# A change to a kernel

A Trainium2 kernel in Tile. Each change is traced through the code before it is run; then its result is given, and at the end why.

## The inputs

From the reference program:

~~~python
D_MODEL = 1024
BATCH = 1
SEQ = 256
DEPTH = 1
HEAD_DIM = 64
A_Q_HEADS = 8
A_KV_HEADS = 2
A_GROUP = A_Q_HEADS // A_KV_HEADS
B_HEADS = 4
B_V_DIM = 2 * HEAD_DIM
A_Q = A_Q_HEADS * HEAD_DIM
A_KV = A_KV_HEADS * HEAD_DIM
B_QK = B_HEADS * 2 * HEAD_DIM
B_V = B_HEADS * B_V_DIM
MIX_WIDTH = A_Q + B_V
IN_WIDTH = A_Q + 2 * A_KV + 2 * B_QK + B_V
D_FF = 4 * D_MODEL
GRID_W = 64
ROPE_THETA = 10000.0
REL_BUCKETS = 32
REL_MAX_DIST = 128
Q_BLOCK = 128
EPS = 1e-6
D_FF_2 = 2816
MLSTM_HEADS = 4
MLSTM_DQK = 128
MLSTM_DV = 256
MLSTM_CHUNK = 64
CONV_WIDTH = 4
FOX_HEADS = 16
FOX_DH = 64
FOX_BLOCK = 128
N_MOD = 9
MLSTM_QK = MLSTM_HEADS * MLSTM_DQK
MLSTM_V = MLSTM_HEADS * MLSTM_DV
FOX_W = FOX_HEADS * FOX_DH
MIX_SPLITS = (MLSTM_QK, MLSTM_QK, MLSTM_V, MLSTM_V, MLSTM_HEADS, MLSTM_HEADS, FOX_W, FOX_W, FOX_W, FOX_HEADS, D_MODEL, D_MODEL)
MIX_WIDTH_2 = 2 * MLSTM_QK + 2 * MLSTM_V + 2 * MLSTM_HEADS + 3 * FOX_W + FOX_HEADS + 2 * D_MODEL
def setup_inputs(seed=0):
    out = dict(first_inputs(seed))
    for name, value in second_inputs(seed + 1).items():
        if name != "x":
            out[name + "_2"] = value
    return out
def setup_inputs(seed=0):
    import zlib
    import numpy as np
    out = dict(_drawn_inputs(seed))
    spreads = {}
    factors = {'a_q_norm_g': 8.0,
     'a_k_norm_g': 8.0,
     'lambda_k1': 187.904,
     'lambda_q2': 7.536,
     'lambda_k2': 8.0,
     'b_ada_2': 6.011,
     'ffn1_norm_g_2': 8.0,
     'mix_norm_g_2': 8.0,
     'conv_w_2': 19.656,
     'conv_b_2': 200.0,
     'mlstm_norm_g_2': 55.491,
     'fox_q_norm_g_2': 8.0,
     'fox_k_norm_g_2': 8.0,
     'ffn2_norm_g_2': 8.0,
     'lambda_q1': 64.0}
    for name, (base, spread) in spreads.items():
        noise = np.random.default_rng([zlib.crc32(name.encode()), seed]).standard_normal(out[name].shape)
        drawn = base * np.exp(spread * noise) if base else spread * noise
        out[name] = __import__('jax').numpy.asarray(drawn.astype(out[name].dtype))
    for name, factor in factors.items():
        out[name] = (out[name] * factor).astype(out[name].dtype)
    return out
~~~

## The kernel

This version passes the check below. Parts that the changes do not touch are left out, as marked.

~~~python
import math
from collections import deque
from contextlib import ExitStack
import numpy as np
import concourse.bass as bass
import concourse.tile as tile
from concourse import bass_isa, mybir
from concourse._compat import with_exitstack
F32 = mybir.dt.float32
F32R = mybir.dt.float32r
BF16 = mybir.dt.bfloat16
AF = mybir.ActivationFunctionType
ALU = mybir.AluOpType
AX = mybir.AxisListType.X
PSUM = bass.MemoryType.PSUM
EPS = 1e-6
NEG = -3.0e38
P = 128
D = 1024
S = 256
FF1 = 4096
FF2 = 2816
LAM0 = 0.8 - 0.6 * math.exp(0.0)
def constants():
    inv = (1.0 / (np.float32(10000.0) ** (np.arange(0, 32, 2, dtype=np.float32) / np.float32(32)))).astype(np.float32)
    pos = np.arange(S)
    ang = [(p.astype(np.float32)[:, None] * inv[None, :]).astype(np.float32) for p in (pos // 64, pos % 64)]
    cos, sin = [np.cos(a) for a in ang], [np.sin(a) for a in ang]
    rope_c = np.concatenate([cos[0], cos[0], cos[1], cos[1]], axis=1).astype(np.float32)
    rope_s = np.concatenate([-sin[0], sin[0], -sin[1], sin[1]], axis=1).astype(np.float32)
    rel = np.arange(-255, 257)
    n = np.abs(rel)
    bucket = np.where(n < 8, n, 8 + sum((n >= t).astype(int) for t in (12, 16, 23, 32, 46, 64, 91))) + 16 * (rel > 0)
    onehot = np.zeros((32, 512), np.float32)
    onehot[bucket, np.arange(512)] = 1.0
    i = np.arange(P)
    ident = np.eye(P, dtype=np.float32)
    tri = (i[:, None] <= i[None, :]).astype(np.float32)
    mask_q = np.where(i[None, :] > i[:, None], NEG, 0.0).astype(np.float32)
    sel = np.zeros((P, 32), np.float32)
    for part in range(3):
        for h in range(16):
            sel[32 * part + h, h] = 1.0
            sel[32 * part + h, 16 + h] = -1.0
    packed = np.concatenate([tri, mask_q, np.ascontiguousarray(mask_q.T), sel], axis=1)
    rope = np.concatenate([rope_c[:P], rope_c[P:], rope_s[:P], rope_s[P:]], axis=1)
    return {"ident": ident, "packed": np.ascontiguousarray(packed), "rope": np.ascontiguousarray(rope), "onehot": onehot}
C_TRI, C_MQ, C_MT, C_SEL, C_WIDTH = 0, 128, 256, 384, 416
C_RC, C_RS = 0, 128
class Stream:
    RAW, HL = 4, 6
    def __init__(self, nc, pool):
        self.nc, self.pool = nc, pool
        self.items = []
        self.raw = {}
        self.out = {}
        self.n_load = self.n_split = 0
        self.live = 0
    def add(self, w, k, c0, n, use=None):
        self.items.append((w, k, c0, n, use))
        return len(self.items) - 1
    def load_to(self, i):
        while self.n_load < min(i, len(self.items)):
            w, k, c0, n, _ = self.items[self.n_load]
            r = self.pool.tile([P, 2, 512], F32, tag="raw", name=f"raw{self.n_load}", bufs=self.RAW)
            self.nc.sync.dma_start(r[:, :, :n], w[k * P : (k + 2) * P, c0 : c0 + n].rearrange("(k p) c -> p k c", p=P))
            self.raw[self.n_load] = r
            self.n_load += 1
    def split_to(self, i):
        nc = self.nc
        while self.n_split < min(i, len(self.items)):
            j = self.n_split
            w, k, c0, n, use = self.items[j]
            if use is None and self.live == self.HL:
                break
            self.load_to(j + self.RAW)
            r = self.raw.pop(j)
            if use is not None:
                use(r, k, c0, n)
            else:
                hi = self.pool.tile([P, 2, 512], F32R, tag="hi", name=f"hi{j}", bufs=self.HL)
                lo = self.pool.tile([P, 2, 512], F32R, tag="lo", name=f"lo{j}", bufs=self.HL)
                nc.scalar.activation(hi[:, :, :n], r[:, :, :n], AF.Copy)
                nc.vector.tensor_tensor(lo[:, :, :n], r[:, :, :n], hi[:, :, :n].bitcast(F32), ALU.subtract)
                self.out[j] = (hi, lo)
                self.live += 1
            self.n_split += 1
        self.load_to(self.n_split + self.RAW)
    def need(self, items):
        self.split_to(items[-1] + 1)
        assert self.n_split > items[-1]
    def done(self, items):
        for i in items:
            del self.out[i]
            self.live -= 1
@with_exitstack
def body(ctx: ExitStack, tc: tile.TileContext, a: dict, out: bass.AP, stop: str = ""):
    nc = tc.nc
    W = {k: v[0] for k, v in a.items() if k not in ("ident", "packed", "rope", "onehot", "rel_bias")}
    const = ctx.enter_context(tc.tile_pool(name="const", bufs=1))
    wp = ctx.enter_context(tc.tile_pool(name="wp", bufs=1))
    big = ctx.enter_context(tc.tile_pool(name="big", bufs=10))
    modp = ctx.enter_context(tc.tile_pool(name="modp", bufs=4))
    scr = ctx.enter_context(tc.tile_pool(name="scr", bufs=3))
    sml = ctx.enter_context(tc.tile_pool(name="sml", bufs=4))
    pacc = ctx.enter_context(tc.tile_pool(name="pacc", bufs=4, space=PSUM))
    paux = ctx.enter_context(tc.tile_pool(name="paux", bufs=4, space=PSUM))
    dram = ctx.enter_context(tc.tile_pool(name="dram", bufs=1, space=bass.MemoryType.DRAM))
    phase = ExitStack()
    ph = phase.enter_context(tc.tile_pool(name="phase1", bufs=1))
    def acc():
        return pacc.tile([P, 512], F32, tag="acc", name="acc")
    def aux(dt=F32):
        return paux.tile([P, 512], dt, tag="aux", name="aux")
    def bigt(shape, dt=F32, name="big"):
        return big.tile(shape, dt, tag="big", name=name)
    def s512(name="s512", bufs=7):
        return scr.tile([P, 512], F32, tag="s512", name=name, bufs=bufs)
    def small(n, name="small"):
        return sml.tile([P, n], F32, tag=f"small{n}", name=name, bufs=6)
    x = const.tile([P, 2, D], F32, name="x")
    nc.sync.dma_start(x[:, 0, :], W["x"][0:P, :])
    ident = const.tile([P, P], F32, name="ident")
    def bcast(name):
        g = modp.tile([P, D], F32, tag="gB", name=name, bufs=1)
        nc.sync.dma_start(g, W[name].partition_broadcast(P))
        return g
    g_attn = bcast("attn_norm_g")
    nc.sync.dma_start(ident, a["ident"])
    st = Stream(nc, wp)
    def chunk_items(w, k0, k1, c0, n):
        return [st.add(w, k, c0, n) for k in range(k0, k1, 2)]
    mha = const.tile([P, 16], F32, name="mha")
    nc.vector.memset(mha, -0.5)
    def rsq(out_, in_, n):
        nc.gpsimd.tensor_tensor(out_, in_, mha[:, :n], ALU.pow)
    def block(ps, xh, xl, k0, items, t, n, first, last):
        nk = 2 * len(items)
        for i, it in enumerate(items):
            hi, lo = st.out[it]
            for j in range(2):
                k = k0 + 2 * i + j
                h, l = xh(k, t), xl(k, t)
                f = first and i == 0 and j == 0
                z = last and 2 * i + j == nk - 1
                nc.tensor.matmul(ps[:, :n], h, hi[:, j, :n], start=f, stop=False)
                nc.tensor.matmul(ps[:, :n], h, lo[:, j, :n], start=False, stop=False)
                nc.tensor.matmul(ps[:, :n], l, hi[:, j, :n], start=False, stop=z)
        if t == 1:
            st.done(items)
    def views(xh, xl):
        return (lambda k, t: xh[:, k, t * P : (t + 1) * P]), (lambda k, t: xl[:, k, t * P : (t + 1) * P])
    later = deque()
    def flush(keep=0):
        while len(later) > keep:
            later.popleft()()
    def chunk(xv, items, n, evac, ahead=4):
        st.need(items)
        for t in range(2):
            ps = acc()
            if t == 0:
                st.split_to(items[-1] + 1 + ahead)
            half = (len(items) + 1) // 2
            block(ps, *xv, 0, items[:half], t, n, True, False)
            yield
            block(ps, *xv, 2 * half, items[half:], t, n, False, True)
            flush()
            evac(t, ps)
            yield
    def opening(xv, i0, n0, ev0, i1, n1, ev1):
        st.need(i0)
        norms[0]()
        p00 = acc()
        block(p00, *xv, 0, i0, 0, n0, True, True)
        ev0(0, p00)
        st.split_to(i1[1] + 1)
        p10 = acc()
        block(p10, *xv, 0, i1[:2], 0, n1, True, False)
        norms[1]()
        p01 = acc()
        block(p01, *xv, 0, i0, 1, n0, True, True)
        flush()
        ev0(1, p01)
        st.need(i1)
        block(p10, *xv, 4, i1[2:], 0, n1, False, True)
        flush()
        ev1(0, p10)
        st.split_to(i1[-1] + 3)
        p11 = acc()
        block(p11, *xv, 0, i1, 1, n1, True, True)
        flush()
        ev1(1, p11)
        st.split_to(i1[-1] + 5)
    def run(g):
        for _ in g:
            pass
    filler = deque()
    def fill(n=1):
        for _ in range(n):
            while filler:
                try:
                    next(filler[0])
                    break
                except StopIteration:
                    filler.popleft()
    def drain():
        while filler:
            fill()
    def to_hl(src, xh, xl, k0, t, nb=4, g=None):
        ps = aux()
        for b in range(nb):
            nc.tensor.transpose(ps[:, b * P : (b + 1) * P], src[:, b * P : (b + 1) * P], ident)
        v = ps[:, : nb * P].rearrange("p (b q) -> p b q", q=P)
        dh = xh[:, k0 : k0 + nb, t * P : (t + 1) * P]
        dl = xl[:, k0 : k0 + nb, t * P : (t + 1) * P]
        if g is None:
            nc.scalar.activation(dh, v, AF.Copy)
            nc.vector.tensor_tensor(dl, v, dh.bitcast(F32), ALU.subtract)
        else:
            nc.scalar.activation(dh, v, AF.Identity, bias=0.0, scale=g)
            nc.vector.scalar_tensor_tensor(dl, v, g, dh.bitcast(F32), ALU.mult, ALU.subtract)
    ssq = {}
    def sumsq(t, half):
        if half == 0:
            ssq[t] = small(2, "ssq")
        junk = s512("junk")
        nc.scalar.activation(junk, x[:, t, half * 512 : (half + 1) * 512], AF.Square, scale=1.0 / 32.0, accum_out=ssq[t][:, half : half + 1])
    def rstd_of(t):
        v = small(1, "var")
        nc.vector.tensor_scalar(v, ssq[t][:, 0:1], ssq[t][:, 1:2], EPS, ALU.add, ALU.add)
        r = small(1, "rstd")
        rsq(r, v, 1)
        return r
    def xnorm(t, g, sh, xh, xl):
        r = rstd_of(t)
        us = []
        for half in range(2):
            c = slice(half * 512, (half + 1) * 512)
            u = s512("u")
            nc.vector.scalar_tensor_tensor(u, x[:, t, c], r, g[:, c], ALU.mult, ALU.mult)
            if sh is not None:
                nc.vector.tensor_tensor(u, u, sh[:, c], ALU.add)
            us.append(u)
        def pe():
            for half in range(2):
                to_hl(us[half], xh, xl, 4 * half, t)
        return pe
    def head_norm(src, nh, hd, dst, bufs=4):
        n = nh * hd
        sq = s512("sq")
        nc.scalar.activation(sq[:, :n], src, AF.Square, scale=1.0 / math.sqrt(hd))
        m = small(8, "ms")
        nc.vector.tensor_reduce(m[:, :nh], sq[:, :n].rearrange("p (h d) -> p h d", d=hd), AX, ALU.add)
        nc.vector.tensor_scalar(m[:, :nh], m[:, :nh], EPS, None, ALU.add)
        r = small(8, "rs")
        rsq(r[:, :nh], m[:, :nh], nh)
        nc.vector.tensor_tensor(
            dst.rearrange("p (h d) -> p h d", d=hd),
            src.rearrange("p (h d) -> p h d", d=hd),
            r[:, :nh].unsqueeze(2).to_broadcast([P, nh, hd]),
            ALU.mult,
        )
    w_in = W["w_in"]
    mod = {}
    accs = {}
    def ada_items(m):
        def use(r, k, c0, n):
            o = c0 - m * D
            if k == 0 and o == 0:
                accs[m] = modp.tile([P, D], F32, tag="mod", name=f"macc{m}")
                nc.gpsimd.memset(accs[m], 0.0)
                nc.sync.dma_start(accs[m][0:1, :], W["b_ada_2"][m * D : (m + 1) * D].unsqueeze(0))
            for j in range(2):
                v = accs[m][:, o : o + n]
                nc.vector.scalar_tensor_tensor(v, r[:, j, :n], sc[:, k + j : k + j + 1], v, ALU.mult, ALU.add)
            if k == 6 and o + n == D:
                mod[m] = modp.tile([P, D], F32, tag="mod", name=f"mod{m}")
                nc.gpsimd.partition_all_reduce(mod[m], accs[m], P, bass_isa.ReduceOp.add)
                if m % 3 == 1:
                    g = bcast(("ffn1_norm_g_2", "mix_norm_g_2", "ffn2_norm_g_2")[m // 3])
                    nc.vector.scalar_tensor_tensor(mod[m], mod[m], 1.0, g, ALU.add, ALU.mult)
        return [(W["w_ada_2"], k, m * D + o, 512, use) for k in range(0, 8, 2) for o in (0, 512)]
    def add_ada(lst, n):
        for _ in range(n):
            if lst:
                st.add(*lst.pop(0))
    ada = ada_items(0) + ada_items(1) + ada_items(2)
    it_kava = chunk_items(w_in, 0, 8, 512, 256)
    it_qa = chunk_items(w_in, 0, 8, 0, 512)
    add_ada(ada, 1)
    it_kb = chunk_items(w_in, 0, 8, 1280, 512)
    add_ada(ada, 1)
    it_qb = chunk_items(w_in, 0, 8, 768, 512)
    add_ada(ada, 1)
    it_vb = chunk_items(w_in, 0, 8, 1792, 512)
    add_ada(ada, 1)
    it_wo = []
    for kh in (0, 4):
        it_wo.append([chunk_items(W["w_out"], kh, kh + 4, n * 512, 512) for n in range(2)])
        add_ada(ada, 1)
    def down_items(w, groups, last, ada, share):
        its = []
        for n in range(2):
            its.append([])
            for i, (k0, k1) in enumerate(groups):
                its[n].append((k0, chunk_items(w, k0, k1, n * 512, 512)))
                add_ada(ada, share[n] * (i + 1) // len(groups) - share[n] * i // len(groups))
        return its, (last[0], [chunk_items(w, *last, n * 512, 512) for n in range(2)])
    def ffn_items(w_i, w_o, ada):
        its = []
        for c in range(6):
            n = 512 if c < 5 else 256
            ia = chunk_items(w_i, 0, 8, c * 512, n)
            add_ada(ada, 1)
            ib = chunk_items(w_i, 0, 8, FF2 + c * 512, n)
            add_ada(ada, 1)
            its.append((ia, ib, n))
        ito = down_items(w_o, ((0, 8), (8, 16)), (16, 22), ada, (4, 4))
        return its, ito
    it_up = []
    for c in range(8):
        it_up.append(chunk_items(W["w_up"], 0, 8, c * 512, 512))
        add_ada(ada, 1 + (c % 4 == 3))
    it_dn = down_items(W["w_down"], ((0, 8), (8, 16), (16, 26)), (26, 32), ada, (5, 3))
    it_f1i, it_f1o = ffn_items(W["ffn1_w_in_2"], W["ffn1_w_out_2"], ada_items(3) + ada_items(4))
    ada = ada_items(5) + ada_items(6) + ada_items(7)
    it_mix = {}
    for nm, c0, cs in (
        ("vm", 1024, 2), ("qm", 0, 1), ("km", 512, 1), ("qf", 3080, 2), ("kf", 4104, 2), ("vf", 5128, 2),
        ("om", 2048, 2), ("gb", 7192, 2), ("ga", 6168, 2),
    ):
        it_mix[nm] = []
        for c in range(cs):
            it_mix[nm].append(chunk_items(W["w_mix_2"], 0, 8, c0 + c * 512, 512))
            add_ada(ada, 1 + (c == 1))
    it_bb = [chunk_items(W["w_branch_b_2"], 0, 8, n * 512, 512) for n in range(2)]
# ... lines 337 to 344 left out
    XH, XL = bigt([P, 8, S], F32R, "XH"), bigt([P, 8, S], F32R, "XL")
# ... lines 346 to 352 left out
    packed = const.tile([P, C_WIDTH], F32, name="packed")
    nc.sync.dma_start(packed, a["packed"])
    rope_t = ph.tile([P, 256], F32, name="rope_t")
    nc.sync.dma_start(rope_t, a["rope"])
    rb = const.tile([32, 4], F32, name="rb")
    nc.sync.dma_start(rb, a["rel_bias"])
    gq = ph.tile([P, 2, 64], F32, name="gq")
    nc.sync.dma_start(gq[:, 0, :], W["a_q_norm_g"].partition_broadcast(P))
    nc.sync.dma_start(gq[:, 1, :], W["a_k_norm_g"].partition_broadcast(P))
    lamv = ph.tile([P, 4, 64], F32, name="lamv")
    for i, nm in enumerate(("lambda_q1", "lambda_k1", "lambda_q2", "lambda_k2")):
        nc.sync.dma_start(lamv[:, i, :], W[nm].partition_broadcast(P))
    rows = ph.tile([P, P], F32, name="rows")
    nc.gpsimd.memset(rows, 0.0)
    r0 = {}
    nr = 0
# ... lines 369 to 384 left out
    def col(nm, i=0):
        return cols[:, r0[nm] + i : r0[nm] + i + 1]
    gater = const.tile([P, 8, 24], F32, name="gater")
    gateh = const.tile([P, 8, 24], F32R, name="gateh")
    gatel = const.tile([P, 8, 24], F32R, name="gatel")
    gbias = const.tile([P, 24], F32, name="gbias")
# ... lines 391 to 395 left out
    ones = const.tile([P, P], F32, name="ones")
    nc.gpsimd.memset(ones, 1.0)
    identb = const.tile([P, P], BF16, name="identb")
    maskq = const.tile([P, 2 * P], BF16, name="maskq")
    maskt = const.tile([P, P], BF16, name="maskt")
    selb = const.tile([96, 32], BF16, name="selb")
    nc.gpsimd.tensor_copy(identb, ident)
    for i in range(2):
        nc.gpsimd.tensor_copy(maskq[:, i * P : (i + 1) * P], packed[:, C_MQ : C_MQ + P])
    nc.gpsimd.tensor_copy(maskt, packed[:, C_MT : C_MT + P])
    nc.gpsimd.tensor_copy(selb, packed[:96, C_SEL : C_SEL + 32])
    psr = aux()
    nc.tensor.transpose(psr[:, :P], rows, ident)
    cols = const.tile([P, P], F32, name="cols")
    nc.vector.tensor_copy(cols, psr[:, :P])
    gbq = const.tile([P, 1], F32, name="gbq")
    nc.vector.tensor_scalar(gbq, cols[:, r0["b_q_norm_g"] : r0["b_q_norm_g"] + 1], 0.125, None, ALU.mult)
    sc = const.tile([P, 8], F32, name="sc")
    nc.scalar.activation(sc, cols[:, r0["c_2"] : r0["c_2"] + 8], AF.Silu)
    fqg = const.tile([P, 8], F32, name="fqg")
    nc.vector.tensor_scalar(fqg, cols[:, r0["fox_q_norm_g_2"] : r0["fox_q_norm_g_2"] + 8], 0.125, None, ALU.mult)
    gbk = cols[:, r0["b_k_norm_g"] : r0["b_k_norm_g"] + 1]
    gsub = const.tile([P, 1], F32, name="gsub")
    nc.vector.tensor_scalar(gsub, cols[:, r0["b_subln_g"] : r0["b_subln_g"] + 1], 1.0 - LAM0, None, ALU.mult)
    rc = ph.tile([P, 2, 2, 64], F32, name="rc")
    rs = ph.tile([P, 2, 2, 64], F32, name="rs")
    gsw = ph.tile([P, 2, 64], F32, name="gsw")
    gv, gw = gq.rearrange("p w (a b c) -> p w a b c", a=2, b=2), gsw.rearrange("p w (a b c) -> p w a b c", a=2, b=2)
    for b in range(2):
        nc.gpsimd.tensor_copy(gw[:, :, :, b, :], gv[:, :, :, 1 - b, :])
    for t in range(2):
        for w in range(2):
# ... lines 428 to 432 left out
    lam = const.tile([P, 1], F32, name="lam")
    lt = ph.tile([P, 2, 64], F32, name="lt")
    ls = const.tile([P, 2], F32, name="ls")
    lv = lamv.rearrange("p (a b) d -> p a b d", b=2)
    nc.vector.tensor_tensor(lt, lv[:, :, 0, :], lv[:, :, 1, :], ALU.mult)
    nc.vector.tensor_reduce(ls, lt, AX, ALU.add)
    nc.scalar.activation(ls, ls, AF.Exp)
    nc.vector.tensor_scalar(lam, ls[:, 0:1], ls[:, 1:2], LAM0, ALU.subtract, ALU.add)
    psb = aux()
    oh = s512("oh")
# ... lines 443 to 447 left out
    toep = dram.tile([4, P * (pitch + 1)], F32, name="toep")
# ... lines 449 to 455 left out
    va = ph.tile([P, 2, P], F32, name="va")
    kaT = ph.tile([P, S], F32, name="kaT")
    def rope(nrm, t, w, nh, dst):
# ... lines 459 to 469 left out
        nc.vector.tensor_tensor(
            dst, m1[:, :n].rearrange("p (g j d) -> p g j d", g=g, d=64), m2[:, :n].rearrange("p (g j d) -> p g j d", g=g, d=64), ALU.add
        )
    def ev_kava(t, ps):
        nc.scalar.activation(va[:, t, :], ps[:, 128:256], AF.Copy)
        kn, kr = s512("kn"), s512("kr")
        head_norm(ps[:, :128], 2, 64, kn[:, :128])
        rope(kn[:, :128].rearrange("p (h d) -> p h d", d=64), t, 1, 2, kr[:, :128].rearrange("p (g j d) -> p g j d", g=1, d=64))
        def pe():
            p2 = aux()
            nc.tensor.transpose(p2[:, :P], kr[:, :P], ident)
            nc.scalar.activation(kaT[:, t * P : (t + 1) * P], p2[:, :P], AF.Copy)
        later.append(pe)
# ... lines 483 to 490 left out
        def pe():
            p2 = aux()
            for b in range(4):
                nc.tensor.transpose(p2[:, b * P : (b + 1) * P], qr[:, b * P : (b + 1) * P], ident)
            nc.scalar.activation(qaT[:, :, t * P : (t + 1) * P], p2.rearrange("p (b q) -> p b q", q=P), AF.Copy)
# ... lines 496 to 500 left out
        def f(t, ps):
            kn = s512("kn")
            head_norm(ps, 8, 64, kn)
            def pe():
                p2 = aux()
                for b in range(4):
                    nc.tensor.transpose(p2[:, b * P : (b + 1) * P], kn[:, b * P : (b + 1) * P], ident)
                nc.scalar.activation(
                    dst[:, :, t * P : (t + 1) * P], p2.rearrange("p (b q) -> p b q", q=P), AF.Identity, bias=0.0, scale=g
                )
            later.append(pe)
        return f
    def ev_vb(t, ps):
        nc.scalar.activation(vb[:, t, :], ps, AF.Copy)
    MH, ML = bigt([P, 8, S], F32R, "MH"), bigt([P, 8, S], F32R, "ML")
    mv = views(MH, ML)
    def wout_half(its_all, kh, pss, xv_, evac):
        its = its_all[kh]
        st.need(its[0] + its[1])
        for t in range(2):
            for n in range(2):
                if kh == 0:
                    pss[n, t] = acc()
                block(pss[n, t], *xv_, 4 * kh, its[n], t, 512, kh == 0, kh == 1)
                if kh == 1:
                    evac(n, t, pss[n, t])
                yield
        st.split_to(its[1][-1] + 5)
    def pipelined(units, stages, nf=1):
        n, m = len(units), len(stages)
        for i in range(n + m - 1):
            for s in range(m):
                u = i - s
                if 0 <= u < n:
                    stages[s](units[u])
            fill(nf)
    def gqa():
        pv, rec, ex, exT = {}, {}, {}, {}
        def scores(u):
            qt, jp, g = u
            if jp == g == 0:
                rec[qt] = small(8, "rec")
            ps = aux()
            for i in range(2):
# ... lines 545 to 547 left out
                )
            nm, sm = small(2, "nm"), small(2, "sm")
            nc.vector.tensor_reduce(nm, ps.rearrange("p (g k) -> p g k", g=2), AX, ALU.max, negate=True)
            e = s512("e")
            for i in range(2):
# ... lines 553 to 556 left out
        def trans(u):
            e = ex.pop(u)
            p2 = aux()
            for b in range(4):
                nc.tensor.transpose(p2[:, b * P : (b + 1) * P], e[:, b * P : (b + 1) * P], ident)
            eT = s512("eT")
            nc.scalar.activation(eT, p2, AF.Copy)
            exT[u] = eT
# ... lines 565 to 585 left out
    def diff():
        pv, at, atT = {}, {}, {}
        def scores(u):
            qt, hp = u
            s = []
            nm, sm, rr = small(4, "nm"), small(4, "sm"), small(4, "rr")
            for c in range(2):
                ps = aux()
# ... lines 594 to 600 left out
                nc.vector.tensor_tensor(
                    s[c].rearrange("p (h k) -> p h k", h=2), ps.rearrange("p (h k) -> p h k", h=2),
                    bias[:, 2 * hp : 2 * hp + 2, qt, :], ALU.add,
                )
                nc.vector.tensor_reduce(nm[:, 2 * c : 2 * c + 2], s[c].rearrange("p (h k) -> p h k", h=2), AX, ALU.max, negate=True)
                for i in range(2):
                    z = 2 * c + i
# ... lines 608 to 617 left out
        def trans(u):
            att = at.pop(u)
            p2 = aux()
            for b in range(4):
                nc.tensor.transpose(p2[:, b * P : (b + 1) * P], att[:, b * P : (b + 1) * P], ident)
            aT = s512("aT")
            nc.scalar.activation(aT, p2, AF.Copy)
            atT[u] = aT
# ... lines 626 to 657 left out
    def ev_res(n, t, ps):
        c = slice(n * 512, (n + 1) * 512)
        nc.vector.tensor_tensor(x[:, t, c], ps, x[:, t, c], ALU.add)
        sumsq(t, n)
    g_mlp = bcast("mlp_norm_g")
    XH, XL = bigt([P, 8, S], F32R, "XH"), bigt([P, 8, S], F32R, "XL")
    def ev_wo(n, t, ps):
        ev_res(n, t, ps)
        if n == 1:
            norms[t] = xnorm(t, g_mlp, None, XH, XL)
    run(wout_half(it_wo, 1, wo_ps, mv, ev_wo))
    xv = views(XH, XL)
    U = [(bigt([P, 8, S], F32R, f"UH{g}"), bigt([P, 8, S], F32R, f"UL{g}")) for g in range(4)]
    def ev_up(c):
        def f(t, ps):
            r = s512("r")
            nc.scalar.activation(r, ps, AF.Relu)
            nc.scalar.activation(r, r, AF.Square)
            later.append(lambda: to_hl(r, U[c // 2][0], U[c // 2][1], 4 * (c % 2), t))
        return f
# ... lines 678 to 700 left out
    def uviews(U):
        return (lambda k, t: U[k // 8][0][:, k % 8, t * P : (t + 1) * P]), (lambda k, t: U[k // 8][1][:, k % 8, t * P : (t + 1) * P])
    XH, XL = bigt([P, 8, S], F32R, "XH"), bigt([P, 8, S], F32R, "XL")
    xv = views(XH, XL)
    def ev_dn(n, t, ps):
        ev_res(n, t, ps)
        if n == 1:
            norms[t] = xnorm(t, mod[1], mod[0], XH, XL)
    down(*it_dn, uviews(U), ev_dn)
    def ev_gated(m, f, last):
        def ev(n, t, ps):
            c = slice(n * 512, (n + 1) * 512)
            d = s512("d")
            nc.vector.scalar_tensor_tensor(d, ps, f, mod[m][:, c], ALU.mult, ALU.mult)
            nc.vector.tensor_tensor(x[:, t, c], x[:, t, c], d, ALU.add)
            if last:
                nc.sync.dma_start(out[t * P : (t + 1) * P, c], x[:, t, c])
            else:
                sumsq(t, n)
                if n == 1:
                    norms[t] = xnorm(t, mod[m + 2], mod[m + 1], XH, XL)
        return ev
    def ffn(its_in, its_out, xv, m, last):
        nonlocal XH, XL
        U = [(bigt([P, 8, S], F32R, f"UH{g}"), bigt([P, 8, S], F32R, f"UL{g}")) for g in range(3)]
        s_ = {}
        def ev_a(n):
            def f(t, ps):
                s_[t] = s512("silu")
                nc.scalar.activation(s_[t][:, :n], ps[:, :n], AF.Silu)
            return f
        def ev_b(c, n):
            def f(t, ps):
                u = s_[t]
                nc.vector.tensor_tensor(u[:, :n], u[:, :n], ps[:, :n], ALU.mult)
                later.append(lambda: to_hl(u, U[c // 2][0], U[c // 2][1], 4 * (c % 2), t, nb=n // P))
            return f
# ... lines 738 to 743 left out
        if not last:
            XH, XL = bigt([P, 8, S], F32R, "XH"), bigt([P, 8, S], F32R, "XL")
# ... lines 746 to 748 left out
    ph = ctx.enter_context(tc.tile_pool(name="phase2", bufs=1))
    g_ml = ph.tile([P, D], F32, name="g_ml")
    nc.sync.dma_start(g_ml, W["mlstm_norm_g_2"].rearrange("h d -> (h d)").partition_broadcast(P))
    ones4 = ph.tile([4, S], F32, name="ones4")
    nc.gpsimd.memset(ones4, 1.0)
    w_mix = W["w_mix_2"]
    b_mix = W["b_mix_2"]
    def biased(c0, n=512):
        b = ph.tile([P, 512], F32, tag="bb", name="bb", bufs=2)
        nc.sync.dma_start(b[:, :n], b_mix[c0 : c0 + n].partition_broadcast(P))
        return b
    vm = bigt([P, 2, 4, 257], F32, "vm")
    nc.gpsimd.memset(vm[:, :, :, 256:257], 1.0)
    def ev_vm(c):
        b = biased(1024 + c * 512)
        def f(t, ps):
            nc.vector.tensor_tensor(
                vm[:, t, 2 * c : 2 * c + 2, :S], ps.rearrange("p (h d) -> p h d", h=2), b.rearrange("p (h d) -> p h d", h=2), ALU.add
            )
        return f
# ... lines 769 to 777 left out
    gt = ph.tile([P, 2, 24], F32, name="gt")
    nc.vector.tensor_tensor(gt, gps[:, :48].rearrange("p (t c) -> p t c", t=2), gbias.unsqueeze(1).to_broadcast([P, 2, 24]), ALU.add)
    gl = ph.tile([P, 2, 20], F32, name="gl")
    lf = ph.tile([P, 2, 20], F32, name="lf")
# ... lines 782 to 786 left out
    FA = ph.tile([P, 2, 36], F32, name="FA")
    nc.gpsimd.memset(FA, 0.0)
    Bg = ph.tile([P, 2, 4], F32, name="Bg")
    tri = packed[:, C_TRI : C_TRI + P]
    def gates_pe1():
        ps = aux()
        nc.tensor.matmul(ps[:, 0:20], tri, lf[:, 0, :], start=True, stop=True)
        nc.tensor.matmul(ps[:, 20:40], ones, lf[:, 0, :], start=True, stop=False)
        nc.tensor.matmul(ps[:, 20:40], tri, lf[:, 1, :], start=False, stop=True)
        v = ps[:, :40].rearrange("p (t c) -> p t c", t=2)
        nc.vector.tensor_copy(Bg, v[:, :, 0:4])
        nc.vector.tensor_copy(FA[:, :, 0:16], v[:, :, 4:20])
        nc.vector.tensor_tensor(FA[:, :, 32:36], gt[:, :, 0:4], Bg, ALU.subtract)
    FP = ph.tile([96, 384], BF16, name="FP")
    AP = ph.tile([96, 384], BF16, name="AP")
    nc.gpsimd.memset(FP, 0.0)
    nc.gpsimd.memset(AP, 0.0)
    eM = ph.tile([P, 2, 4], F32, name="eM")
    def parts(src, n, dst, o):
        r = s512("r16")[:16, :S]
        b = ph.tile([16, S], BF16, tag="b16", name="b16", bufs=2)
        nc.vector.tensor_copy(b[:n, :], src)
        nc.vector.tensor_copy(dst[0:n, :S], b[:n, :])
        nc.vector.tensor_tensor(r[:n, :], src, b[:n, :], ALU.subtract)
        nc.vector.tensor_copy(b[:n, :], r[:n, :])
        nc.vector.tensor_copy(dst[32 : 32 + n, :S], b[:n, :])
        nc.vector.tensor_tensor(r[:n, :], r[:n, :], b[:n, :], ALU.subtract)
        nc.vector.tensor_copy(dst[64 : 64 + n, :S], r[:n, :])
        nc.vector.tensor_copy(dst[:, S:384], dst[:, o : o + P])
    Arow = ph.tile([4, S], F32, name="Arow")
    def gates_pe2():
        ps = aux()
        for t in range(2):
            nc.tensor.transpose(ps[:36, t * P : (t + 1) * P], FA[:, t, :], ident)
        arow = s512("arow")[:16, :S]
        nc.vector.tensor_copy(arow[:4, :], ps[32:36, :S])
        parts(ps[0:16, :S], 16, FP, 0)
        nc.vector.tensor_tensor_scan(Arow, ones4, arow[:4, :], 0.0, ALU.mult, ALU.max)
        parts(Arow, 4, AP, P)
    def gates_pe3():
        ps = aux()
        for t in range(2):
            nc.tensor.transpose(ps[:, t * 4 : (t + 1) * 4], Arow[:, t * P : (t + 1) * P], ident[:4, :4])
        nc.vector.tensor_tensor(eM, ps[:, :8].rearrange("p (t h) -> p t h", t=2), Bg, ALU.add)
        nc.scalar.activation(eM, eM, AF.Exp, scale=-1.0)
    qkm = bigt([P, 8, S], F32, "qkm")
    def conv(blk, ps):
        z, y = s512("z"), s512("y")
        nc.gpsimd.memset(z[:, 0:3], 0.0)
        nc.scalar.activation(z[:, 3:259], ps, AF.Identity, bias=col("b_mix_2", blk), scale=1.0)
        nc.vector.tensor_scalar(y[:, :S], z[:, 0:S], col("conv_w_2", blk), col("conv_b_2", blk), ALU.mult, ALU.add)
        for j in range(1, 4):
            nc.vector.scalar_tensor_tensor(y[:, :S], z[:, j : j + S], col("conv_w_2", 8 * j + blk), y[:, :S], ALU.mult, ALU.add)
        nc.scalar.activation(qkm[:, blk, :], y[:, :S], AF.Silu)
    def qk_chunk(c, items):
# ... lines 842 to 869 left out
    def ev_plain(dst, c, c0):
        b = biased(c0 + c * 512)
        def f(t, ps):
            nc.vector.tensor_tensor(dst[:, t, c * 512 : (c + 1) * 512], ps, b, ALU.add)
        return f
    qfT, kfT, vf = bigt([P, 8, S], F32, "qfT"), bigt([P, 8, S], F32, "kfT"), bigt([P, 2, D], F32, "vf")
    def ev_f(dst, c, c0, gain):
        b = biased(c0 + c * 512)
        def f(t, ps):
            z = s512("z")
            nc.vector.tensor_tensor(z, ps, b, ALU.add)
            head_norm(z, 8, 64, z)
            def pe():
                p2 = aux()
                for i in range(4):
                    nc.tensor.transpose(p2[:, i * P : (i + 1) * P], z[:, i * P : (i + 1) * P], ident)
                for i in range(4):
                    nc.scalar.activation(dst[:, 4 * c + i, t * P : (t + 1) * P], p2[:, i * P : (i + 1) * P], AF.Identity, bias=0.0, scale=gain(4 * c + i))
            later.append(pe)
        return f
    def later_chunk(its, mk):
        for c in range(2):
            yield from chunk(xv, its[c], 512, mk(c))
# ... lines 893 to 896 left out
    den = ph.tile([P, 2, 4], F32, name="den")
    hms = ph.tile([P, 2, 4], F32, name="hms")
    def mlstm():
        sd, sts = {}, {}
        def scores(h):
# ... lines 902 to 908 left out
            nc.tensor.matmul(pd[:, S:384], identb, maskt, start=False, stop=True)
            dt = s512("dt")
            nc.scalar.activation(dt[:, 0:S], pd[:, 0:S], AF.Exp, bias=FA[:, 0, 32 + h : 33 + h])
            nc.scalar.activation(dt[:, S : S + P], pd[:, S : S + P], AF.Exp, bias=FA[:, 1, 32 + h : 33 + h])
            nc.vector.scalar_tensor_tensor(dt[:, : S + P], pk[:, : S + P], P ** -0.5, dt[:, : S + P], ALU.mult, ALU.mult)
            sts[h] = dt
        def nums(h):
            dt = sts.pop(h)
            for t in range(2):
                ps = aux()
                o = ps[:, :257]
                if t == 0:
                    nc.tensor.matmul(o, dt[:, 0:P], vm[:, 0, h, :], start=True, stop=True)
                else:
                    nc.tensor.matmul(o, dt[:, P:S], vm[:, 0, h, :], start=True, stop=False)
                    nc.tensor.matmul(o, dt[:, S : S + P], vm[:, 1, h, :], start=False, stop=True)
                junk = s512("junk")
                nc.scalar.activation(junk[:, :S], ps[:, :S], AF.Square, scale=1.0 / 16.0, accum_out=hms[:, t, h : h + 1])
# ... lines 927 to 930 left out
    co = ph.tile([P, 2, 4], F32, name="co")
    ct = ph.tile([P, 2, 4], F32, name="ct")
    nc.vector.scalar_tensor_tensor(co, den, -1.0, den, ALU.mult, ALU.max)
    nc.vector.tensor_tensor(co, co, eM, ALU.max)
    nc.vector.reciprocal(co, co)
    nc.vector.tensor_tensor(ct, co, co, ALU.mult)
    nc.vector.tensor_tensor(ct, ct, hms, ALU.mult)
    nc.vector.tensor_scalar(ct, ct, EPS, None, ALU.add)
    cr = ph.tile([P, 2, 4], F32, name="cr")
    rsq(cr.rearrange("p t h -> p (t h)"), ct.rearrange("p t h -> p (t h)"), 8)
    nc.vector.tensor_tensor(co, co, cr, ALU.mult)
    drain()
# ... lines 943 to 950 left out
    def fox():
        ex, exT, pv, rec = {}, {}, {}, {}
        def scores(h):
            b, g = divmod(h, 2)
            hs = slice(g * 64, (g + 1) * 64)
            if h % 4 == 0:
                rec[h // 4] = small(8, "rec")
            ps = aux()
            sp = selb[:, h : h + 1]
# ... lines 960 to 965 left out
            nc.tensor.matmul(ps[:, S:384], qfT[hs, b, 0:P], kfT[hs, b, 0:P], start=False, stop=True)
            nm, sm = small(2, "nm"), small(2, "sm")
            e = s512("e")
            for t, v in ((0, slice(S, 384)), (1, slice(0, S))):
                nc.vector.tensor_reduce(nm[:, t : t + 1], ps[:, v], AX, ALU.max, negate=True)
                nc.scalar.activation(e[:, v], ps[:, v], AF.Exp, bias=nm[:, t : t + 1], accum_out=sm[:, t : t + 1])
            nc.vector.reciprocal(rec[h // 4].rearrange("p (t h) -> p t h", t=2)[:, :, h % 4], sm)
            ex[h] = e
        def trans(h):
            e = ex.pop(h)
            p2 = aux()
            for i in range(3):
                nc.tensor.transpose(p2[:, i * P : (i + 1) * P], e[:, i * P : (i + 1) * P], ident)
            eT = s512("eT")
            nc.scalar.activation(eT[:, :384], p2[:, :384], AF.Copy)
            exT[h] = eT
# ... lines 982 to 1008 left out
    for t in range(2):
        nc.scalar.activation(om[:, t, :], om[:, t, :], AF.Sigmoid)
        nc.gpsimd.tensor_tensor(om[:, t, :], om[:, t, :], g_ml, ALU.mult)
    for t in range(2):
        nc.scalar.activation(ga[:, t, :], ga[:, t, :], AF.Sigmoid)
    mg = bigt([P, 2, D], F32, "mg")
    yaH, yaL = bigt([P, 8, S], F32R, "yaH"), bigt([P, 8, S], F32R, "yaL")
    def ev_bb(c):
        v = slice(c * 512, (c + 1) * 512)
        def f(t, ps):
            nc.vector.tensor_tensor(mg[:, t, v], gb[:, t, v], ps, ALU.mult)
        return f
# ... lines 1021 to 1033 left out
    def ev_ba(c):
        v = slice(c * 512, (c + 1) * 512)
        def f(t, ps):
            d = s512("d")
            nc.vector.tensor_tensor(d, ga[:, t, v], ps, ALU.mult)
            nc.vector.tensor_tensor(mg[:, t, v], mg[:, t, v], d, ALU.add)
            later.append(lambda: to_hl(mg[:, t, v], mgH, mgL, 4 * c, t))
        return f
# ... lines 1042 to 1044 left out
    XH, XL = bigt([P, 8, S], F32R, "XH"), bigt([P, 8, S], F32R, "XL")
# ... lines 1046 to 1052 left out
_INS = [
# ... lines 1054 to 1059 left out
def kernel(**inputs):
# ... lines 1061 to 1066 left out
    for name, v in named:
        arrays[f"in_{name}_dram"] = v
        aps[name] = nc.dram_tensor(f"in_{name}_dram", v.shape, mybir.dt.from_np(v.dtype), kind="ExternalInput").ap()
    out = nc.dram_tensor("out_0_dram", (1, S, D), F32, kind="ExternalOutput").ap()
# ... lines 1071 to 1075 left out
~~~

## The check

Each version is built for the chip and then run in the instruction-level simulator with its race detector on. The run must end, and the outputs must be finite and agree with the reference within bounds. A version can fail by a data race, a semaphore race, a deadlock, NaN or inf, wrong values, a read of memory that it has not written, or a refusal by the build. The simulator fills memory that was never written with NaN and refuses most reads of bytes that still belong to an earlier tile. Tile gives a tile its slot at its first write; tiles of one tag take their slots in the order in which the code first writes them, while other ready work may be reordered; a deadlock over slots is found when the kernel is built.

## Change 1, to the kernel above

~~~diff
--- before.py
+++ after.py
@@ -8,6 +8,7 @@
 from concourse._compat import with_exitstack
 F32 = mybir.dt.float32
 F32R = mybir.dt.float32r
+I32 = mybir.dt.int32
 BF16 = mybir.dt.bfloat16
 AF = mybir.ActivationFunctionType
 ALU = mybir.AluOpType
@@ -130,10 +131,13 @@
     st = Stream(nc, wp)
     def chunk_items(w, k0, k1, c0, n):
         return [st.add(w, k, c0, n) for k in range(k0, k1, 2)]
-    mha = const.tile([P, 16], F32, name="mha")
-    nc.vector.memset(mha, -0.5)
-    def rsq(out_, in_, n):
-        nc.gpsimd.tensor_tensor(out_, in_, mha[:, :n], ALU.pow)
+    def rsq(y, v, n):
+        h = small(n, "h")
+        nc.vector.tensor_scalar(y.bitcast(I32), v.bitcast(I32), -0.5, 1597463007.0, ALU.mult, ALU.add)
+        for _ in range(3):
+            nc.vector.tensor_tensor(h, y, y, ALU.mult)
+            nc.vector.scalar_tensor_tensor(h, h, -0.5, v, ALU.mult, ALU.mult)
+            nc.vector.scalar_tensor_tensor(y, h, 1.5, y, ALU.add, ALU.mult)
     def block(ps, xh, xl, k0, items, t, n, first, last):
         nk = 2 * len(items)
         for i, it in enumerate(items):
~~~

### Trace

1. The hunks in order.
   - Hunk 1 adds `I32 = mybir.dt.int32`, a dtype name only.
   - Hunk 2 removes the tile `mha`, its memset and the GpSimd `pow` in `rsq`. The new `rsq(y, v, n)` takes a scratch `h = small(n, "h")` (tag `small{n}`, 6 slots, [P, n] F32) and issues ten VectorE instructions: one `tensor_scalar` on int32 views, then three rounds of three fp32 instructions.

2. Who else reads `mha`? In the printed lines only the old `rsq` did. Callers of `rsq` are `rstd_of` (n=1), `head_norm` (n=nh: 2 or 8 in the printed calls) and the mLSTM tail (n=8, rearranged views). The arguments keep their order, so no printed reader loses a writer.

3. Does the integer line form the seed? `nc.vector.tensor_scalar(y.bitcast(I32), v.bitcast(I32), -0.5, 1597463007.0, ALU.mult, ALU.add)` reads the bits of v as an integer. The Trainium skill's VectorE page says that compute is fp32 internally, with integer operands converted. Thus the value is 0x5f3759df − i/2 in fp32, converted back to int32 on the write. For v = 1.0, i = 1065353216; half is 532676608; the difference is 1064786399, whose float is near 0.966. fp32 spacing near 1.06e9 is 64 (128 above 2^30), so rounding disturbs the seed by about 64 to 128 units of 2^23, near 1e-5 relative. 1597463007 as an fp32 immediate rounds to within 64. Both are harmless to a seed, whose own error is about 3.4 percent.

4. Is raw-bit mode triggered by the int32 dtype instead? That mode belongs to bitwise and shift operations on the scalar-operand page; mult and add are arithmetic. The immediate is fp32 whatever the dtype. The int32 output is in SBUF, 4 bytes, aligned. Range: v positive gives i below 2^31 and a result above 5e8, below 1.6e9, so no overflow.

5. Do the Newton lines iterate correctly? h = y·y; then `(h * -0.5) * v` = −0.5·v·y²; then `(h + 1.5) * y` = y(1.5 − 0.5·v·y²). That is the standard step. Relative error 3.4e-2 goes to about 1.75e-3, then 4.6e-6, then about 3e-11, so fp32 rounding remains. Three trips suffice for any v in normal range.

6. Can v be zero, negative or huge? Each printed caller adds EPS to a mean of squares, so v ≥ 1e-6 there. For v = 1e-6, y ≈ 1000, y² ≈ 1e6, product ≈ 1. In the mLSTM tail, `ct = co*co*hms + EPS`; co is a reciprocal of a max of |den| and eM. If eM is tiny, ct may grow, but with v = 1e30, y = 1e-15 and y² = 1e-30, still normal. A v that is inf was already unsafe to form and would have made `ct` infinite before this change too; old pow gave 0, whereas here i = 0x7f800000 gives a finite y and inf·y² leads to infinities. That requires co² above 3e38, which eM or |den| below 5e-20 would need; den is at hand as a sum with scores, so nothing printed points there.

7. Are shapes consistent? `small(n, "h")` is [P, n]. n=1: y, v are [P, 1]. `head_norm` passes `r[:, :nh]` and `m[:, :nh]`, [P, nh], with h [P, nh] too. mLSTM: `cr.rearrange("p t h -> p (t h)")` is [P, 8]. The bitcast of a sliced or rearranged fp32 view keeps the 4-byte size; `hi[:, :, :n].bitcast(F32)` already uses the call on a slice. In-place forms `h, h` and `y, h, …, y` match elementwise exactly, with no offset overlap.

8. Do slots deadlock? Tag `small8`: in `head_norm`, ms, rs, h are written in the order m, r, h. r is first written by the seed before h, and the order of tile() calls differs from nothing that matters. Six slots: `rec` tiles in gqa and fox also live in `small8`. fox holds rec[0..3] by key h // 4; with release after use only a couple are live, and head_norm for chunks runs as filler alongside. Per head_norm three tiles, each released by VectorE work in program order: h after the last Newton line, m one line earlier, r at the closing multiply. A write needing a slot waits for one while all six are held, or while a tile of its tag that the code first writes earlier has not yet taken its slot. With two rec live, three more fit, and the next head_norm's tiles recycle slots already finished.

9. Could that cycle occur in-order? In a ring, a fresh tile would be blocked on an old rec only if it is the sixth `small8` first write after it. Each fox unit has one `fill(1)` step; a later-chunk evac occurs every second step, so a four-head rec may span two evacs. 

10. Does step 9 assume a ring? Slots come from a free pool, so a live rec only removes itself from the six; at most two rec plus m, r and h make five. Tags `small1` (var, rstd, h) and `small2` (two ssq, h, and nm and sm for units in flight) gain one short-lived tile. Its readers are VectorE lines immediately after its writer, waiting on no later allocation. No cycle is shown.

11. Are ordering and memory sound? Every new instruction is VectorE on SBUF tiles. The skill warns that same-engine read-after-write is not safe without a wait; Tile tracks these accesses and emits the semaphores, and the int32 bitcast names the same bytes of the same tile. y is written in full before `h = y·y`, and h before its reads. v's writers are earlier VectorE lines. Start partitions are all 0, so two-input quadrants agree.

12. Weighing: the riskiest access is the int32 seed write to y, read as F32 next. Fp32 arithmetic on the converted integer, with the +0.5-percent-scale tolerance of three Newton steps, closes it. The remaining doubt is whether the builder accepts fp32 immediates with int32 operands; the skill's statement that integers are converted and immediates are fp32 supports it. A pass is forecast.

Verdict before the run: it passes the check (chance of passing: 82 in 100).

### Result

The version passed the check.

## Why change 1 passed

A near version produced NaN or inf:

~~~text
NonfiniteError: ssq_2754 has 1 nonfinite elements, 0.78125%
~~~

From that version to this one:

~~~diff
--- before.py
+++ after.py
@@ -9,4 +9,5 @@
 F32 = mybir.dt.float32
 F32R = mybir.dt.float32r
+I32 = mybir.dt.int32
 BF16 = mybir.dt.bfloat16
 AF = mybir.ActivationFunctionType
@@ -131,8 +132,11 @@
     def chunk_items(w, k0, k1, c0, n):
         return [st.add(w, k, c0, n) for k in range(k0, k1, 2)]
-    mha = const.tile([P, 16], F32, name="mha")
-    nc.vector.memset(mha, -0.5)
-    def rsq(out_, in_, n):
-        nc.vector.tensor_tensor(out_, in_, mha[:, :n], ALU.max)
+    def rsq(y, v, n):
+        h = small(n, "h")
+        nc.vector.tensor_scalar(y.bitcast(I32), v.bitcast(I32), -0.5, 1597463007.0, ALU.mult, ALU.add)
+        for _ in range(3):
+            nc.vector.tensor_tensor(h, y, y, ALU.mult)
+            nc.vector.scalar_tensor_tensor(h, h, -0.5, v, ALU.mult, ALU.mult)
+            nc.vector.scalar_tensor_tensor(y, h, 1.5, y, ALU.add, ALU.mult)
     def block(ps, xh, xl, k0, items, t, n, first, last):
         nk = 2 * len(items)
~~~

The rule comes from the code: `rsq` must return v to the power −0.5, since `xnorm`, `head_norm` and the mLSTM tail multiply by its result.

The riskiest place is the seed, `nc.vector.tensor_scalar(y.bitcast(I32), v.bitcast(I32), -0.5, 1597463007.0, ALU.mult, ALU.add)`. It is meaningful only if the bits of v are taken as an integer and the result is stored as one; the Trainium skill says integer operands are converted to fp32 inside VectorE. At v = 1.0 the seed is 1064786399, read back as about 0.966. The fp32 steps of 64 to 128 there move a seed by about 1e-5. The three rounds ending in `nc.vector.scalar_tensor_tensor(y, h, 1.5, y, ALU.add, ALU.mult)` take 3.4e-2 to 1.8e-3, 4.7e-6 and about 3e-11. Each printed caller adds `EPS` first, so v stays positive.

The near version ran `ALU.max` against −0.5. With v positive that returns v itself, so activations were multiplied by their variance instead of divided by its root. Likely the growth through successive norms overflowed a `Square` sum: the message names an `ssq` tile, and 0.78125% is one of 128 elements, the size of one `accum_out` column. Which block overflowed is not shown.

The trace in hindsight. The forecast was right; steps 3 and 5 decided it.

Step 12, "+0.5-percent-scale tolerance of three Newton steps": step 5's own count leaves about 3e-11 before fp32 rounding. Step 6, "eM or |den| below 5e-20": `co` inverts their maximum, so both must be that small; a large `hms` could also overflow `ct` sooner. Step 8 puts `h` always in `small8`: with nh = 2 it is [P, 2], tag `small2`.

Steps 8 to 10 rest on left-out parts of fox and pvs. That `head_norm` fills alongside fox is a guess: `drain()` stands before fox. The result settles that the builder takes fp32 immediates on int32 views and that no slot deadlock arises; int32 rounding on the chip is not run.

To carry over. When a power is replaced by an integer-bit seed with Newton rounds, compute one seed through fp32 conversion, square the error round by round, and confirm every caller keeps the argument positive.
